# A change to a kernel

A Trainium2 kernel in raw Bass. Each change is traced through the code before it is run; then its result is given, and at the end why.

## The inputs

From the reference program:

~~~python
D_MODEL = 1024
BATCH = 1
SEQ = 256
DEPTH = 2
GRID_W = 64
CTX_LEN = 256
D_INNER = 2 * D_MODEL
SSD_WIDTH = D_INNER // 2
SSD_HEAD_DIM = 64
SSD_HEADS = SSD_WIDTH // SSD_HEAD_DIM
SSD_GROUPS = 2
SSD_STATE = 128
SSD_TAPS = 5
SSD_CHUNK = 128
CONF_WIDTH = D_INNER // 4
CONF_TAPS = 31
SC_WIDTH = D_INNER // 4
SC_TAPS = 3
D_FF = 2816
N_MOD = 9
MACARON_WEIGHT = 0.5
EPS = 1e-6
GN = SSD_GROUPS * SSD_STATE
XBC_WIDTH = SSD_WIDTH + 2 * GN
SSD_IN = XBC_WIDTH + 2 * SSD_HEADS
IN_WIDTH = SSD_IN + SSD_WIDTH + 2 * CONF_WIDTH + 3 * SC_WIDTH
kernel_name = "hybrid_ssd_conformer_shortconv_dit_block"
_drawn_inputs = setup_inputs
def setup_inputs(seed: int = 0) -> dict:
    key = jax.random.key(seed)
    ks = iter(jax.random.split(key, 32))
    nrm = lambda shape, s: jax.random.normal(next(ks), shape, jnp.float32) * s
    L = DEPTH
    dt0 = jnp.exp(jax.random.uniform(next(ks), (L, 2, SSD_HEADS), jnp.float32, np.log(1e-3), np.log(1e-1)))
    return {
        'x': nrm((BATCH, SEQ, D_MODEL), 1.0),
        'c': nrm((BATCH, D_MODEL), 1.0),
        'ctx': nrm((BATCH, CTX_LEN, D_MODEL), 1.0),
        'c_ctx': nrm((D_MODEL,), 1.0),
        'w_mod': nrm((L, D_MODEL, N_MOD * D_MODEL), D_MODEL ** -0.5),
        'b_mod': nrm((L, N_MOD * D_MODEL), 0.02),
        'norm_pre': 1.0 + nrm((L, 3, D_MODEL), 0.05),
        'norm_post': 1.0 + nrm((L, 3, D_MODEL), 0.05),
        'ffn_w_gate': nrm((L, 2, D_MODEL, D_FF), D_MODEL ** -0.5),
        'ffn_w_up': nrm((L, 2, D_MODEL, D_FF), D_MODEL ** -0.5),
        'ffn_w_down': nrm((L, 2, D_FF, D_MODEL), D_FF ** -0.5),
        'w_in': nrm((L, D_MODEL, IN_WIDTH), D_MODEL ** -0.5),
        'ssd_conv_w': nrm((L, SSD_TAPS, XBC_WIDTH), SSD_TAPS ** -0.5),
        'ssd_conv_b': nrm((L, XBC_WIDTH), 0.02),
        'ssd_dt_bias': dt0 + jnp.log(-jnp.expm1(-dt0)),
        'ssd_a_log': jnp.log(jax.random.uniform(next(ks), (L, 2, SSD_HEADS), jnp.float32, 1.0, 16.0)),
        'ssd_d': 1.0 + nrm((L, SSD_HEADS), 0.1),
        'ssd_norm': 1.0 + nrm((L, SSD_WIDTH), 0.05),
        'conf_conv_w': nrm((L, CONF_TAPS, CONF_WIDTH), CONF_TAPS ** -0.5),
        'conf_conv_b': nrm((L, CONF_WIDTH), 0.02),
        'conf_ln_g': 1.0 + nrm((L, CONF_WIDTH), 0.05),
        'conf_ln_b': nrm((L, CONF_WIDTH), 0.02),
        'sc_conv_w': nrm((L, SC_TAPS, SC_WIDTH), SC_TAPS ** -0.5),
        'sc_conv_b': nrm((L, SC_WIDTH), 0.02),
        'w_out': nrm((L, D_INNER, D_MODEL), D_INNER ** -0.5),
    }
def setup_inputs(seed=0):
    import zlib
    import numpy as np
    out = dict(_drawn_inputs(seed))
    spreads = {}
    factors = {'ssd_conv_b': 7.398,
     'ssd_d': 6.263,
     'ssd_norm': 3.129,
     'conf_conv_b': 8.0,
     'conf_ln_g': 5.852,
     'conf_ln_b': 35.163,
     'sc_conv_b': 7.854,
     'ctx': 4.19}
    for name, (base, spread) in spreads.items():
        noise = np.random.default_rng([zlib.crc32(name.encode()), seed]).standard_normal(out[name].shape)
        drawn = base * np.exp(spread * noise) if base else spread * noise
        out[name] = jnp.asarray(drawn.astype(out[name].dtype))
    for name, factor in factors.items():
        out[name] = (out[name] * factor).astype(out[name].dtype)
    return out
~~~

## The kernel

This version passes the check below. Parts that the changes do not touch are left out, as marked.

~~~python
from contextlib import ExitStack
import concourse.bass as bass
from concourse import mybir
F32 = mybir.dt.float32
F32R = mybir.dt.float32r
BF16 = mybir.dt.bfloat16
ALU = mybir.AluOpType
ACT = mybir.ActivationFunctionType
P = 128
CTX = 256
TOK = 512
TT = TOK // P
# ... lines 13 to 17 left out
class Signal:
    def __init__(self, sem):
        self.sem, self.base, self.count = sem, 0, 0
    def inc(self, n=1):
        self.count += n
        return self.sem
    def at(self, k):
        return k + self.base if not isinstance(k, int) or k > 0 else self.base
    def landed(self, k):
        return 16 * k + self.base
    def own(self, but=0):
        return self.count - but
class Kern:
    def end_phase(self, split_ahead=True):
        for s in self.signals:
            s.base = s.count
# ... lines 34 to 51 stand in the diff
    return w[k0 * P:(k0 + kn) * P, bass.ds(c0, 2 * P)].rearrange("(k p) n -> p k n", p=P)
def load_panel(K, sp, slot, src, kn):
    sp.dma_start(K.raw[:, slot, 0:kn, :], src).then_inc(K.raw_full[slot].inc(16), 16)
# ... lines 55 to 57 left out
    ins = K.nc.scalar.activation(K.wh[:, half, 0:kn, :], K.raw[:, slot, 0:kn, half * P:half * P + P],
                                 ACT.Copy)
# ... lines 60 to 62 left out
    ins = K.nc.vector.tensor_tensor(K.wl[:, half, 0:kn, :], K.raw[:, slot, 0:kn, half * P:half * P + P],
                                    r32(K.wh[:, half, 0:kn, :]), ALU.subtract)
# ... lines 65 to 68 left out
    for half in range(2):
        ins = K.nc.scalar.activation(K.wh[:, half, :, :], K.raw[:, 0, :, half * P:half * P + P], ACT.Copy)
        ins.then_inc(K.hi_done.inc(), 1)
def split_ahead_dve(K, dve):
    for half in range(2):
        dve.wait_ge(K.hi_done.sem, K.hi_done.own(1 - half))
        ins = K.nc.vector.tensor_tensor(K.wl[:, half, :, :], K.raw[:, 0, :, half * P:half * P + P],
                                        r32(K.wh[:, half, :, :]), ALU.subtract)
        ins.then_inc(K.lo_done.inc(), 1)
def product_half(K, pe, bank, half, kn, xh, xl, tok, first, last, nth, ready=None, after_k=None):
    t0, tn = tok
# ... lines 80 to 86 left out
        ins = K.nc.tensor.matmul(bank[:, 0:tn], K.wl[:, half, k, :], h, start=False, stop=last and k == kn - 1)
# ... lines 88 to 91 left out
    t0, tn = tok
# ... lines 93 to 95 left out
        for half, k in ((0, step), (1, step - behind)):
# ... lines 97 to 105 left out
def load_mod(K, sp, w_mod, q, panel):
    sp.wait_ge(K.mod_lo.sem, K.mod_lo.at(2 * panel))
    sp.dma_start(K.raw_mod[:, :, :], panel_src(w_mod, 0, 8, P * q)).then_inc(K.mod_full.inc(16), 16)
def mod_hi(K, act, h, parity, panel):
    act.wait_ge(K.mod_full.sem, K.mod_full.landed(panel + 1))
    act.wait_ge(K.mod_mm.sem, K.mod_mm.at(h))
    ins = K.nc.scalar.activation(K.mod_split[:, 0], K.raw_mod[:, :, parity * P:parity * P + P], ACT.Copy)
    ins.then_inc(K.mod_hi_done.inc(), 1)
def mod_lo(K, dve, h, parity):
    dve.wait_ge(K.mod_hi_done.sem, K.mod_hi_done.at(h + 1))
# ... lines 116 to 149 stand in the diff
    for t in range(tok[1] // P):
        ins = K.nc.tensor.matmul(K.bank[5][:, t:t + 1], src[:, t * P:t * P + P], K.ones[:, 0:1],
                                 start=j == 0 and t == 0, stop=j == n - 1, skip_group_check=True)
    ins.then_inc(K.stat_done.inc(), 1)
def rstd_dve(K, dve, tok, width, stats, nth):
    n = tok[1] // P
    dve.wait_ge(K.stat_done.sem, K.stat_done.at(stats))
    ins = K.nc.vector.tensor_scalar(K.ms[:, 0:n], K.bank[5][:, 0:n], 1.0 / width, EPS, ALU.mult, ALU.add)
    ins.then_inc(K.dve_step.inc(), 1)
    dve.wait_ge(K.dve_step.sem, K.dve_step.own())
    K.nc.vector.reciprocal(K.ms[:, 0:n], K.ms[:, 0:n]).then_inc(K.ms_ready.inc(), 1)
    dve.wait_ge(K.rstd_ready.sem, K.rstd_ready.at(nth))
    ins = K.nc.vector.tensor_tensor(
        K.diag[:, 0:n, :], K.ident[:, :].unsqueeze(1).to_broadcast([P, n, P]),
        K.rstd[:, 0:n].unsqueeze(2).to_broadcast([P, n, P]), ALU.mult)
# ... lines 165 to 172 left out
    ins = K.nc.tensor.matmul(K.bank[6][:, 0:n], K.ones[:, :],
                             K.diag[:, 0:n // P, :].rearrange("p t n -> p (t n)"), start=True, stop=True)
    ins.then_inc(K.rb_ready.inc(), 1)
def next_rms_act(K, act, tok, stats, nth):
    t0, tn = tok
# ... lines 178 to 180 left out
        ins = K.nc.scalar.activation(K.sq[:, j % 2, 0:tn], K.res[:, j, t0:t0 + tn], ACT.Square)
# ... lines 182 to 189 left out
def prenorm_act(K, act, layer, which, tok, un_buf, uh):
    t0, tn = tok
    for j in range(8):
        un = un_buf[:, j % 2, :]
        act.wait_ge(K.un_ready.sem, K.un_ready.at(j + 1))
        for s in range(2):
            if s * CTX >= t0:
                a = s * CTX - t0
                ins = K.nc.scalar.activation(un[:, a:a + CTX], un[:, a:a + CTX], ACT.Identity, scale=K.gain[:, j, s:s + 1],
                                             bias=K.mod[:, layer, 24 * which + j, s:s + 1])
# ... lines 200 to 202 left out
def prenorm_dve(K, dve, layer, which, tok, un_buf, uh, ul):
    t0, tn = tok
# ... lines 205 to 207 left out
        ins = nc.vector.tensor_tensor(un_buf[:, j % 2, 0:tn], K.res[:, j, t0:t0 + tn], K.bank[6][:, 0:tn], ALU.mult)
# ... lines 209 to 211 left out
    dve.wait_ge(K.dve_step.sem, K.dve_step.own())
    g = K.par[:, layer, 0, 72 + 8 * which:80 + 8 * which].unsqueeze(2).to_broadcast([P, 8, 2])
    nc.vector.tensor_tensor(K.gain[:, :, :], K.gain[:, :, :], g, ALU.mult).then_inc(K.dve_step.inc(), 1)
    dve.wait_ge(K.dve_step.sem, K.dve_step.own())
    normed(0)
    for j in range(8):
# ... lines 218 to 220 left out
        ins = nc.vector.tensor_tensor(ul[:, j, t0:t0 + tn], un_buf[:, j % 2, 0:tn], r32(uh[:, j, t0:t0 + tn]), ALU.subtract)
        ins.then_inc(K.ul_ready.inc(), 1)
def post_gain_dve(K, dve, layer, which, weight):
    nc = K.nc
    gate = K.mod[:, layer, 8 * (3 * which + 2):8 * (3 * which + 3), :]
    nc.vector.tensor_scalar(K.pgain[:, :, :], gate, weight, None, ALU.mult).then_inc(K.dve_step.inc(), 1)
    dve.wait_ge(K.dve_step.sem, K.dve_step.own())
    g = K.par[:, layer, 0, 96 + 8 * which:104 + 8 * which].unsqueeze(2).to_broadcast([P, 8, 2])
    nc.vector.tensor_tensor(K.pgain[:, :, :], K.pgain[:, :, :], g, ALU.mult).then_inc(K.pgain_ready.inc(), 1)
def post_tile_act(K, act, bank, j, tok, y, stats):
    t0, tn = tok
    if stats + j >= 2:
        act.wait_ge(K.stat_done.sem, K.stat_done.at(stats + j - 1))
# ... lines 234 to 240 left out
def residual_dve(K, dve, tok, y, stats, nth, norm_follows):
    t0, tn = tok
# ... lines 243 to 245 left out
    def add(tiles):
# ... lines 247 to 267 left out
    t0, tn = tok
    for j in range(POOL_TILES):
        pool.wait_ge(K.yr_ready.sem, K.yr_ready.at(j + 1))
        ins = K.nc.gpsimd.tensor_tensor(K.res[:, j, t0:t0 + tn], K.res[:, j, t0:t0 + tn], y[:, j, 0:tn], ALU.add)
        ins.then_inc(K.res_ready.inc(), 1)
def residual_rms_act(K, act, tok, y, nth):
    t0, tn = tok
# ... lines 275 to 279 left out
        ins = K.nc.scalar.activation(y[:, j, 0:tn], K.res[:, j, t0:t0 + tn], ACT.Square)
# ... lines 281 to 285 left out
def residual_rms_pe(K, pe, tok, y, nth):
    for i in range(4):
        pe.wait_ge(K.pair_ready.sem, K.pair_ready.at(i + 1))
        for t in range(tok[1] // P):
            ins = K.nc.tensor.matmul(K.bank[5][:, t:t + 1], y[:, 2 * i, t * P:t * P + P], K.ones[:, 0:1],
                                     start=i == 0 and t == 0, stop=i == 3, skip_group_check=True)
# ... lines 292 to 304 stand in the diff
        self.last = [p == max(q for q in range(len(order)) if order[q][0] == order[p][0]) for p in range(len(order))]
    def src(self, p):
        pair, part = self.order[p]
        return panel_src(self.w, self.kstart[part], self.parts[part], 2 * P * pair), self.parts[part]
    def sp(self, sp, following):
        K = self.K
# ... lines 311 to 321 left out
    def pe(self, pe, bank_free, before, ready):
        K, n = self.K, 0
        for p, (pair, part) in enumerate(self.order):
            k0 = self.kstart[part]
            for half in range(2):
# ... lines 327 to 332 left out
                product_half(K, pe, K.bank[2 * (pair % 2) + half], half, self.parts[part], lambda k: self.xh(k0 + k),
                             lambda k: self.xl(k0 + k), self.xtok, self.first[p], self.last[p], self.halves + n,
# ... lines 335 to 348 stand in the diff
        if self.norm_follows:
            residual_rms_pe(K, pe, self.tok, self.y, self.norms + 1)
    def act(self, act, skip=0):
        K = self.K
        for n in range(2 * self.n_panels + 2):
# ... lines 354 to 360 stand in the diff
            if n >= 2 and self.last[p - 1]:
                j = 2 * self.order[p - 1][0] + half
                act.wait_ge(K.half_done.sem, K.half_done.at(self.halves + n - 1))
# ... lines 364 to 368 left out
    def dve(self, dve, skip=0):
        K = self.K
        for n in range(2 * self.n_panels + 2):
            p, half, h = n // 2, n % 2, self.mod_h + n
            if skip <= n < 2 * self.n_panels:
# ... lines 374 to 392 stand in the diff
    w_gate, w_up, w_down = K.w_gate[layer, ff], K.w_up[layer, ff], K.w_down[layer, ff]
    w_mod = K.w_mod[mod_layer] if mod_layer is not None else None
    t0, tn = tok
    FT = K.d_ff // P
    pairs = FT // 2
    with ExitStack() as mem:
        tag = f"{layer}{which}"
# ... lines 400 to 415 stand in the diff
        def _(sp):
            def next_panels(i, gate, up):
                sp.wait_ge(K.lo_done.sem, K.lo_done.at(4 * i + 2))
                load_panel(K, sp, 0, *gate)
                if mods_loop:
                    load_mod(K, sp, w_mod, mod_q + 4 * i + 2, 2 * i + 1)
                sp.wait_ge(K.lo_done.sem, K.lo_done.at(4 * i + 4))
# ... lines 423 to 429 stand in the diff
            next_panels(pairs - 1, out.src(0), out.src(1))
            out.sp(sp, following)
        @block.tensor
        def _(pe):
            def trip(i, first):
                for half in range(4):
# ... lines 436 to 439 left out
                    elif not (first and half == 1):
# ... lines 441 to 451 stand in the diff
                pe.wait_ge(read.sem, read.at(FT))
            def hidden_there(n):
                if n in (0, 4):
                    pe.wait_ge(K.hl_done.sem, K.hl_done.at(16 if n == 0 else FT))
# ... lines 456 to 458 left out
            residual_pool(K, pool, tok, y)
# ... lines 460 to 468 stand in the diff
                act.wait_ge(K.prod_done.sem, K.prod_done.at(2 * i + j - 1))
                nc.scalar.activation(sil[:, j, 0:tn], K.bank[j][:, 0:tn], ACT.Silu).then_inc(K.silu_done.inc(), 1)
            def mod(i, n):
                if mods_loop:
                    mod_hi(K, act, 4 * i + n, n % 2, 2 * i + n // 2)
            def trip(i, first, last):
                if not first:
# ... lines 476 to 482 stand in the diff
                weight_hi(K, act, i, 1, 1, 8, 4 * i + 3)
                mod(i, 2)
                silu(i, 1)
                if not last:
                    weight_hi(K, act, i + 1, 0, 0, 8, 4 * i + 4)
# ... lines 488 to 500 stand in the diff
            prenorm_dve(K, dve, layer, which, tok, sil, uh, ul)
# ... lines 502 to 528 stand in the diff
                mod(i, 2, first)
                if not last:
                    weight_lo(K, dve, 0, 0, 8, 4 * i + 4)
                else:
# ... lines 533 to 547 stand in the diff
class ScanPlan:
    def __init__(self, last):
        self.seqs = (0, 1)
        self.with_y = {0: not last, 1: True}
        self.states = {0: [(0, 0), (1, 0), (1, 1), (0, 1)], 1: [(0, 0), (1, 1)]}
    @staticmethod
    def prev(seq, c, d):
        first = c == 0 if d == 0 else c == 1
# ... lines 556 to 572 left out
NH = len(HALVES)
# ... lines 574 to 590 left out
def mix_in(K, M, layer, last, following):
# ... lines 592 to 596 left out
    with ExitStack() as mem:
        def sb(name, shape, dt=F32):
            return mem.enter_context(nc.sbuf_tensor(f"{name}_{layer}", shape, dt))
# ... lines 600 to 605 left out
        with ExitStack() as early:
            def sb_early(name, shape, dt=F32):
                return early.enter_context(nc.sbuf_tensor(f"{name}_{layer}", shape, dt))
# ... lines 609 to 634 left out
        par = K.par[:, layer]
# ... lines 636 to 639 left out
        def _(sp):
            src = K.w_in[layer][:, DT0:DT0 + 32].rearrange("(k p) n -> p k n", p=P)
            sp.dma_start(wdt[:, :, :], src).then_inc(K.dtw_in.inc(16), 16)
            for p in range(NH // 2):
                panel = w_in_panel(K, layer, p + 2) if p + 2 < NH // 2 else following[p + 2 - NH // 2]
# ... lines 645 to 1150 left out
def mix_out(K, M, layer, last, following):
    nc = K.nc
    tok = LATENT if last else FULL
    t0, tn = tok
    with ExitStack() as mem:
        def sb(name, shape, dt=F32):
            return mem.enter_context(nc.sbuf_tensor(f"{name}_{layer}", shape, dt))
# ... lines 1158 to 1164 stand in the diff
        @block.sync
        def _(sp):
# ... lines 1167 to 1199 left out
        def _(dve):
            def normed(j):
                z = M.xbc[:, j, t0:t0 + tn]
                nc.vector.tensor_tensor(z, z, K.bank[6][:, 0:tn], ALU.mult).then_inc(K.yn_ready.inc(), 1)
            for i in range(8):
# ... lines 1205 to 1211 stand in the diff
            dve.wait_ge(K.rb_ready.sem, K.rb_ready.at(1))
            normed(0)
# ... lines 1214 to 1225 left out
def mixer(K, layer, last, following):
    nc = K.nc
    M = Kern()
    with ExitStack() as mem:
        def sb(name, shape, dt=F32):
            return mem.enter_context(nc.sbuf_tensor(f"{name}_{layer}", shape, dt))
# ... lines 1232 to 1237 left out
PACKS = 3
def param_rows(K, layer):
    I = K.inputs
    rows = lambda ap: ap.rearrange("(a p) -> a p", p=P)
# ... lines 1242 to 1255 left out
PACK_ROWS = (120, 124, 108)
def opening(K, following):
    nc, I = K.nc, K.inputs
    L = K.layers
    with ExitStack() as mem:
        xt = mem.enter_context(nc.sbuf_tensor("xt", [P, TT, 8 * P], F32))
        pr = mem.enter_context(nc.sbuf_tensor("pr", [P, L * PACKS, P], F32))
# ... lines 1263 to 1268 stand in the diff
            panel = K.raw[:, h // 2] if h < 4 else stage[:, h // 2 - 2]
            return panel[:, :, h % 2 * P:h % 2 * P + P]
        @block.sync
        def _(sp):
            sp.dma_start(cr[0:8, :], I["c_ctx"].rearrange("(a p) -> a p", p=P)).then_inc(K.cond_in.inc(16), 16)
            sp.dma_start(cr[8:16, :], I["c"][0].rearrange("(a p) -> a p", p=P)).then_inc(K.cond_in.inc(16), 16)
            for pack, row, src in param_rows(K, 0)[1::2]:
                sp.dma_start(pr[row:row + src.shape[0], pack, :], src).then_inc(K.params_in.inc(16), 16)
# ... lines 1277 to 1285 left out
            for layer in range(L):
                row = I["ssd_d"][layer].rearrange("(o h) -> o h", o=1).to_broadcast([P, 16])
                sp.dma_start(K.dload[:, layer, :], row).then_inc(K.small_in.inc(16), 16)
                for src, dst in ((I["ssd_dt_bias"], K.dtb), (I["ssd_a_log"], K.alog)):
                    row = src[layer].rearrange("(o d) h -> o (d h)", o=1).to_broadcast([P, 32])
# ... lines 1291 to 1295 left out
        def _(pool):
            def select(out, pattern, base, mult, op, fill, after):
                pool.wait_ge(K.const_step.sem, after)
                return nc.gpsimd.affine_select(out=out, in_=out, compare_op=op, fill=fill, base=base,
                                               pattern=pattern, channel_multiplier=mult)
            nc.gpsimd.memset(K.ones[:, :], 1.0).then_inc(K.const_step.inc(), 1)
            nc.gpsimd.memset(K.ident[:, :], 0.0).then_inc(K.const_step.inc(), 1)
            nc.gpsimd.memset(K.tri[:, 0, :], 1.0).then_inc(K.const_step.inc(), 1)
            nc.gpsimd.memset(K.tri[:, 1, :], 1.0).then_inc(K.const_step.inc(), 1)
            nc.gpsimd.memset(K.mask[:, 0, :], 0.0).then_inc(K.const_step.inc(), 1)
# ... lines 1306 to 1318 stand in the diff
        @block.tensor
        def _(pe):
            def params(layer):
                for n in range(PACKS):
                    rows = PACK_ROWS[n]
# ... lines 1324 to 1326 left out
                    if at >= 2:
                        pe.wait_ge(K.turned.sem, K.turned.at(at))
                    ins = nc.tensor.transpose(K.bank[1 + at % 2][:, 0:rows], pr[0:rows, at, :], K.ident[0:rows, 0:rows])
# ... lines 1330 to 1339 stand in the diff
            params(0)
            pe.wait_ge(K.cond_ready.sem, K.cond_ready.at(1))
            mods(0)
            pe.wait_ge(K.x_in.sem, K.x_in.at(16 * TT))
            for j in range(8):
                if j >= 4:
                    pe.wait_ge(K.res_ready.sem, K.res_ready.at(j - 3))
                elif j == 0:
                    pe.wait_ge(K.turned.sem, K.turned.at(1 + PACKS))
# ... lines 1349 to 1351 left out
            next_rms_pe(K, pe, FULL, 0, 1)
            pe.wait_ge(K.params_late.sem, K.params_late.at(16 * (L - 1) * len(param_rows(K, 0))))
# ... lines 1354 to 1360 stand in the diff
                for n in range(PACKS):
                    rows, at = PACK_ROWS[n], layer * PACKS + n
                    act.wait_ge(K.turn.sem, K.turn.at(2 + at + (8 if layer else 0)))
                    ins = nc.scalar.activation(K.par[:, layer, n, 0:rows], K.bank[1 + at % 2][:, 0:rows], ACT.Copy)
                    ins.then_inc(K.turned.inc(), 1)
            def mods(first):
                for h in range(first, first + 8):
                    full = K.raw_full[h // 2] if h < 4 else K.stage_full[h // 2 - 2]
                    act.wait_ge(full.sem, full.landed(1))
                    act.wait_ge(K.mod_mm.sem, K.mod_mm.at(h - 3))
                    ins = nc.scalar.activation(split[:, h % 4, 0], raw_mod(h), ACT.Copy)
                    ins.then_inc(K.mod_hi_done.inc(), 1)
            for pack, row, src in param_rows(K, 0)[0::2]:
                act.dma_start(pr[row:row + src.shape[0], pack, :], src).then_inc(K.params_in.inc(16), 16)
# ... lines 1375 to 1385 stand in the diff
            for j in range(8):
                act.wait_ge(K.turn.sem, K.turn.at(2 + PACKS + j))
                nc.scalar.activation(K.res[:, j, :], K.bank[j % 4][:, :], ACT.Copy).then_inc(K.res_ready.inc(), 1)
# ... lines 1389 to 1391 left out
            mods(8)
            split_ahead_act(K, act)
# ... lines 1394 to 1400 stand in the diff
            for h in range(16):
                if h == 8:
                    next_rms_dve(K, dve, FULL, 0, 1)
# ... lines 1404 to 1417 stand in the diff
                d = K.dload[h, :, :].rearrange("p l (j two) -> p l two j", two=2)[:, :, half, :]
                nc.vector.tensor_copy(K.dskip[h, :, :], d).then_inc(K.small_seen.inc(), 1)
    K.end_phase()
def closing(K):
    nc = K.nc
    with ExitStack() as mem:
        ot = mem.enter_context(nc.sbuf_tensor("ot", [P, 2, 8 * P], F32))
        block = mem.enter_context(nc.Block(no_gpsimd_drain=True))
        @block.tensor
        def _(pe):
            pe.wait_ge(K.res_ready.sem, K.res_ready.own())
# ... lines 1429 to 1448 left out
def hybrid_block(nc, inputs, out):
    K = Kern()
    K.nc, K.inputs, K.out = nc, inputs, out
    K.layers = inputs["w_mod"].shape[0]
    K.d_ff = inputs["ffn_w_gate"].shape[3]
    K.w_mod, K.w_gate, K.w_up, K.w_down = (inputs[n] for n in ("w_mod", "ffn_w_gate", "ffn_w_up", "ffn_w_down"))
    K.w_in, K.w_out = inputs["w_in"], inputs["w_out"]
    assert inputs["w_mod"].shape[1] == 8 * P and K.d_ff % (2 * P) == 0 and 16 * P < K.d_ff <= 24 * P
    L = K.layers
    with ExitStack() as ctx:
        def sb(name, shape, dt=F32):
            return ctx.enter_context(nc.sbuf_tensor(name, shape, dt))
        K.signals = []
        def signal(name):
            K.signals.append(Signal(ctx.enter_context(nc.semaphore(name))))
            return K.signals[-1]
        K.a_exp = signal("a_exp")
        K.act_read = signal("act_read")
        K.act_step = signal("act_step")
        K.b_ready = signal("b_ready")
        K.b_turned = signal("b_turned")
        K.cb_mm = signal("cb_mm")
        K.cb_ready = signal("cb_ready")
        K.cent_ready = signal("cent_ready")
        K.cond_in = signal("cond_in")
        K.cond_ready = signal("cond_ready")
        K.const_step = signal("const_step")
        K.conv_done = signal("conv_done")
        K.cum_read = signal("cum_read")
        K.cum_ready = signal("cum_ready")
        K.decay_ready = signal("decay_ready")
        K.diag_ready = signal("diag_ready")
        K.diff_ready = signal("diff_ready")
        K.dt_abs = signal("dt_abs")
        K.dt_exp = signal("dt_exp")
        K.dt_ln = signal("dt_ln")
        K.dt_out = signal("dt_out")
        K.dt_raw = signal("dt_raw")
        K.dt_ready = signal("dt_ready")
        K.dt_u = signal("dt_u")
        K.dtw_hi = signal("dtw_hi")
        K.dtw_in = signal("dtw_in")
        K.dtw_ready = signal("dtw_ready")
        K.dve_read = signal("dve_read")
        K.dve_step = signal("dve_step")
        K.e_ready = signal("e_ready")
        K.g_ready = signal("g_ready")
        K.half_done = signal("half_done")
        K.hh_done = signal("hh_done")
        K.hi_done = signal("hi_done")
        K.hl_done = signal("hl_done")
        K.ln_ready = signal("ln_ready")
        K.lo_done = signal("lo_done")
        K.m_ready = signal("m_ready")
        K.mean_ready = signal("mean_ready")
        K.mod_evac = signal("mod_evac")
        K.mod_fold = signal("mod_fold")
        K.mod_hi_done = signal("mod_hi_done")
        K.mod_lo = signal("mod_lo")
        K.mod_mm = signal("mod_mm")
        K.mod_row = signal("mod_row")
        K.mod_row_hi = signal("mod_row_hi")
        K.ms_ready = signal("ms_ready")
        K.off_mm = signal("off_mm")
        K.off_used = signal("off_used")
        K.pads_zero = signal("pads_zero")
        K.params_in = signal("params_in")
        K.params_late = signal("params_late")
        K.pgain_ready = signal("pgain_ready")
        K.prod_done = signal("prod_done")
        K.rb_ready = signal("rb_ready")
        K.res_ready = signal("res_ready")
        K.res_tail = signal("res_tail")
        K.yr_ready = signal("yr_ready")
        K.square_ready = signal("square_ready")
        K.pair_ready = signal("pair_ready")
        K.rstd_ready = signal("rstd_ready")
        K.silu_done = signal("silu_done")
        K.small_in = signal("small_in")
        K.small_seen = signal("small_seen")
        K.sq_ready = signal("sq_ready")
# ... lines 1530 to 1560 left out
        K.sq = sb("sq", [P, 2, TOK])
        K.diag = K.sq[:, 0, :].rearrange("p (t n) -> p t n", n=P)
# ... lines 1563 to 1571 stand in the diff
        K.identb = sb("identb", [P, P], BF16)
# ... lines 1573 to 1605 left out
~~~

## The check

Each version is built for the chip and then run in the instruction-level simulator with its race detector on. The run must end, and the outputs must be finite and agree with the reference within bounds. A version can fail by a data race, a semaphore race, a deadlock, NaN or inf, wrong values, a read of memory that it has not written, or a refusal by the build. The simulator fills memory that was never written with NaN and refuses most reads of bytes that still belong to an earlier tile.

## Change 1, to the kernel above

~~~diff
--- before.py
+++ after.py
@@ -34,18 +34,6 @@
         if split_ahead:
             for s in (self.hi_done, self.lo_done):
                 s.base -= 2
-    def loop(self, eng, first, end):
-        return CountedLoop(self, eng, first, end)
-class CountedLoop:
-    def __init__(self, K, eng, first, end):
-        self.K, self.trips, self.fori = K, end - first, eng.Fori(first, end)
-    def __enter__(self):
-        self.before = [s.count for s in self.K.signals]
-        return self.fori.__enter__()
-    def __exit__(self, *exc):
-        for s, b in zip(self.K.signals, self.before):
-            s.count += (s.count - b) * (self.trips - 1)
-        return self.fori.__exit__(*exc)
 def r32(ap):
     return ap.bitcast(F32)
 def panel_src(w, k0, kn, c0):
@@ -116,34 +104,42 @@
     ins = K.nc.vector.tensor_tensor(K.mod_split[:, 1], K.raw_mod[:, :, parity * P:parity * P + P],
                                     r32(K.mod_split[:, 0]), ALU.subtract)
     ins.then_inc(K.mod_lo.inc(), 1)
-def mod_mm(K, pe, h, parity, panel, split):
+COND_AT = P - 4
+def mod_mm(K, pe, h, split, group, group_h):
     pe.wait_ge(K.mod_lo.sem, K.mod_lo.at(h + 1))
-    pe.wait_ge(K.mod_row.sem, K.mod_row.at(panel))
+    if h == group_h and group:
+        pe.wait_ge(K.mod_row.sem, K.mod_row.at(group))
+    row, parity = 4 * ((h - group_h) // 2), h % 2
     for k in range(8):
-        cond = K.cond[:, 4 * k:4 * k + P]
+        cond = K.cond[:, COND_AT + P * k - row:COND_AT + P * k - row + P]
         out = K.bank[4][:, parity * 2 * P:(parity + 1) * 2 * P].rearrange("p (w n) -> p w n", w=2)
-        ins = K.nc.tensor.matmul(out, cond, split[:, :, k, :], start=k == 0, stop=k == 7)
+        ins = K.nc.tensor.matmul(out, cond, split[:, :, k, :], start=h == group_h and k == 0, stop=True, skip_group_check=True)
     ins.then_inc(K.mod_mm.inc(), 1)
-def mod_row(K, dve, panel):
-    dve.wait_ge(K.mod_mm.sem, K.mod_mm.at(2 * panel + 2))
-    dve.wait_ge(K.mod_fold.sem, K.mod_fold.at(panel))
-    parts = K.bank[4][0:4, :].rearrange("p (t w n) -> p w t n", w=2, n=P)
+def mod_rows_dve(K, dve, h, group):
+    dve.wait_ge(K.mod_mm.sem, K.mod_mm.at(h + 1))
+    dve.wait_ge(K.mod_fold.sem, K.mod_fold.at(group))
+    parts = K.bank[4][:, :].rearrange("p (t w n) -> p w t n", w=2, n=P)
     rows = K.rows[:, :].rearrange("p (t n) -> p t n", n=P)
     K.nc.vector.tensor_copy(rows, parts[:, 0]).then_inc(K.mod_row_hi.inc(), 1)
-    dve.wait_ge(K.mod_row_hi.sem, K.mod_row_hi.at(panel + 1))
+    dve.wait_ge(K.mod_row_hi.sem, K.mod_row_hi.at(group + 1))
     K.nc.vector.tensor_tensor(rows, rows, parts[:, 1], ALU.add).then_inc(K.mod_row.inc(), 1)
-def mod_fold(K, pe, panel):
-    pe.wait_ge(K.mod_row.sem, K.mod_row.at(panel + 1))
-    pe.wait_ge(K.mod_evac.sem, K.mod_evac.at(panel))
+def mod_turn_pe(K, pe, group):
+    pe.wait_ge(K.mod_row.sem, K.mod_row.at(group + 1))
+    pe.wait_ge(K.mod_evac.sem, K.mod_evac.at(2 * group))
     for t in range(2):
-        ins = K.nc.tensor.matmul(K.bank[7][:, 2 * t:2 * t + 2], K.rows[:, t * P:t * P + P], K.fold[:, :],
-                                 start=True, stop=True)
+        ins = K.nc.tensor.transpose(K.bank[7][:, t * P:t * P + P], K.rows[:, t * P:t * P + P], K.ident[:, :])
     ins.then_inc(K.mod_fold.inc(), 1)
-def mod_out(K, dve, layer, q, panel):
-    dve.wait_ge(K.mod_fold.sem, K.mod_fold.at(panel + 1))
-    bias = K.par[:, layer, 0, bass.ds(q, 2)].unsqueeze(2).to_broadcast([P, 2, 2])
-    ins = K.nc.vector.tensor_tensor(K.mod[:, layer, bass.ds(q, 2), :],
-                                    K.bank[7][:, 0:4].rearrange("p (q s) -> p q s", s=2), bias, ALU.add)
+def mod_out_dve(K, dve, layer, q, panels, group):
+    dve.wait_ge(K.mod_fold.sem, K.mod_fold.at(group + 1))
+    turned = K.bank[7][:, 0:2 * P].rearrange("p (t j i) -> p t j i", t=2, i=4)[:, :, 0:panels, :]
+    out = K.mod[:, layer, q:q + 2 * panels, :].rearrange("p (j t) s -> p t j s", t=2)
+    bias = K.par[:, layer, 0, q:q + 2 * panels].rearrange("p (j t) -> p t j", t=2)
+    for t in range(2):
+        ins = K.nc.vector.tensor_tensor(out[:, t], turned[:, t, :, 0:2], bias[:, t].unsqueeze(2).to_broadcast([P, panels, 2]), ALU.add)
+    ins.then_inc(K.mod_evac.inc(), 1)
+    dve.wait_ge(K.mod_evac.sem, K.mod_evac.at(2 * group + 1))
+    for t in range(2):
+        ins = K.nc.vector.tensor_tensor(out[:, t], out[:, t], turned[:, t, :, 2:4], ALU.add)
     ins.then_inc(K.mod_evac.inc(), 1)
 def stats_pe(K, pe, src, tok, j, n, nth):
     pe.wait_ge(K.sq_ready.sem, K.sq_ready.at(nth + 1))
@@ -292,13 +288,14 @@
         ins.then_inc(K.stat_done.inc(), 1)
     rstd_pe(K, pe, tok, nth)
 class OutProduct:
-    def __init__(self, K, w, parts, order, xh, xl, tok, xtok, y, halves, panels, stats, norms, norm_follows, mods=0,
+    def __init__(self, K, w, parts, order, xh, xl, tok, xtok, y, halves, panels, stats, norms, norm_follows, gain, mods=0,
                  mod_h=0, mod_layer=0, mod_q=0):
         self.K, self.w, self.parts, self.xh, self.xl, self.tok, self.xtok, self.y = K, w, parts, xh, xl, tok, xtok, y
         self.order = order
         self.halves, self.panels, self.stats, self.norms = halves, panels, stats, norms
         self.mods, self.mod_h, self.mod_layer, self.mod_q = mods, mod_h, mod_layer, mod_q
-        self.norm_follows = norm_follows
+        self.norm_follows, self.gain = norm_follows, gain
+        self.mod_group = 1 if mod_h else 0
         self.kstart = [sum(parts[:n]) for n in range(len(parts))]
         self.n_panels = len(order)
         self.first = [p == min(q for q in range(len(order)) if order[q][0] == order[p][0]) for p in range(len(order))]
@@ -335,14 +332,14 @@
                              ready.get(n))
                 h = self.mod_h + n
                 if n < self.mods:
-                    mod_mm(K, pe, h, half, h // 2, K.mod_split)
-                if half == 1 and 2 <= h and n <= self.mods:
-                    mod_fold(K, pe, h // 2 - 1)
+                    mod_mm(K, pe, h, K.mod_split, self.mod_group, self.mod_h)
+                if n == 0 and self.mod_group:
+                    mod_turn_pe(K, pe, 0)
                 if self.last[p] and pair >= 1:
                     stats_pe(K, pe, K.sq[:, half, :], self.tok, j - 2, 8, self.stats + j - 2)
+                if self.mods and n == min(self.mods + 1, 2 * self.n_panels - 1):
+                    mod_turn_pe(K, pe, self.mod_group)
                 n += 1
-        if self.mods:
-            mod_fold(K, pe, (self.mod_h + self.mods) // 2 - 1)
         for j in (6, 7):
             stats_pe(K, pe, K.sq[:, j % 2, :], self.tok, j, 8, self.stats + j)
         rstd_pe(K, pe, self.tok, self.norms)
@@ -354,7 +351,7 @@
             p, half, h = n // 2, n % 2, self.mod_h + n
             if skip <= n < 2 * self.n_panels:
                 weight_hi(K, act, self.panels + p // 2, p % 2, half, self.parts[self.order[p][1]], self.halves + n)
-            if n == 0:
+            if n == 2:
                 act.wait_ge(K.pgain_ready.sem, K.pgain_ready.at(1))
             if 1 <= n <= self.mods:
                 mod_hi(K, act, h - 1, 1 - half, (h - 1) // 2)
@@ -374,19 +371,19 @@
                 weight_lo(K, dve, p % 2, half, self.parts[self.order[p][1]], self.halves + n)
             if 1 <= n <= self.mods:
                 mod_lo(K, dve, h - 1, 1 - half)
-            if half == 1 and h - 1 >= 2 and n <= self.mods + 1 and self.mods:
-                mod_row(K, dve, (h - 1) // 2 - 1)
-            if 1 <= n <= self.mods:
-                if half == 1 and (h - 1) // 2 >= 2:
-                    self.mod_out(dve, (h - 1) // 2 - 2)
+            if n == 0 and self.mod_group:
+                mod_rows_dve(K, dve, self.mod_h - 1, 0)
+            if n == 1:
+                if self.mod_group:
+                    mod_out_dve(K, dve, self.mod_layer, self.mod_q - self.mod_h, self.mod_h // 2, 0)
+                self.gain(dve)
+            if self.mods and n == self.mods + 1:
+                mod_rows_dve(K, dve, self.mod_h + self.mods - 1, self.mod_group)
         if self.mods:
-            for back in (2, 1):
-                self.mod_out(dve, (self.mod_h + self.mods) // 2 - back)
+            mod_out_dve(K, dve, self.mod_layer, self.mod_q, self.mods // 2, self.mod_group)
         residual_dve(K, dve, self.tok, self.y, self.stats + 8, self.norms, self.norm_follows)
         if self.norm_follows:
             residual_rms_dve(K, dve, self.tok, self.stats + 8, self.norms + 1)
-    def mod_out(self, dve, panel):
-        mod_out(self.K, dve, self.mod_layer, self.mod_q + 2 * panel - self.mod_h, panel)
 def feed_forward(K, layer, which, tok, mod_layer, mod_q, mods_loop, mods_down, following):
     nc = K.nc
     ff = which // 2
@@ -400,16 +397,19 @@
         if mods_loop or mods_down:
             K.raw_mod = mem.enter_context(nc.sbuf_tensor("raw_mod" + tag, [P, 8, 2 * P], F32))
             K.mod_split = mem.enter_context(nc.sbuf_tensor("mod_split" + tag, [P, 2, 8, P], F32R))
+            K.rows = mem.enter_context(nc.sbuf_tensor("mod_rows" + tag, [P, 2 * P], F32))
         hh = mem.enter_context(nc.sbuf_tensor("hh" + tag, [P, FT, tn], F32R))
+        with ExitStack() as under:
+            hf = under.enter_context(nc.sbuf_tensor("hf" + tag, [P, FT, tn], F32))
         hl = mem.enter_context(nc.sbuf_tensor("hl" + tag, [P, FT, tn], F32R))
         with ExitStack() as up_mem:
             uh = up_mem.enter_context(nc.sbuf_tensor("uh" + tag, [P, 8, TOK], F32R))
             ul = up_mem.enter_context(nc.sbuf_tensor("ul" + tag, [P, 8, TOK], F32R))
             sil = up_mem.enter_context(nc.sbuf_tensor("sil" + tag, [P, 2, TOK], F32))
-            hf = up_mem.enter_context(nc.sbuf_tensor("hf" + tag, [P, 2, TOK], F32))
         y = mem.enter_context(nc.sbuf_tensor("y" + tag, [P, 8, TOK], F32))
         out = OutProduct(K, w_down, (8, 8, FT - 16), [(pair, part) for pair in range(4) for part in range(3)], lambda k: hh[:, k, :], lambda k: hl[:, k, :], tok, (0, tn), y,
-                         4 * pairs, pairs, 0, 1, bool(following), mods_down, 4 * pairs if mods_loop else 0, mod_layer,
+                         4 * pairs, pairs, 0, 1, bool(following),
+                         lambda dve: post_gain_dve(K, dve, layer, which, 0.5), mods_down, 4 * pairs if mods_loop else 0, mod_layer,
                          mod_q + (4 * pairs if mods_loop else 0))
         block = mem.enter_context(nc.Block(no_gpsimd_drain=True))
         @block.sync
@@ -423,7 +423,7 @@
                 load_panel(K, sp, 1, *up)
             if mods_loop:
                 load_mod(K, sp, w_mod, mod_q, 0)
-            with K.loop(sp, 0, pairs - 1) as i:
+            for i in range(pairs - 1):
                 next_panels(i, (panel_src(w_gate, 0, 8, 2 * P * i + 2 * P), 8), (panel_src(w_up, 0, 8, 2 * P * i + 2 * P), 8))
                 if mods_loop:
                     load_mod(K, sp, w_mod, mod_q + 4 * i + 4, 2 * i + 2)
@@ -441,11 +441,9 @@
                         product_half(K, pe, K.bank[half], half % 2, 8, lambda k: uh[:, k, :], lambda k: ul[:, k, :], tok,
                                      True, True, 4 * i + half)
                     if mods_loop:
-                        mod_mm(K, pe, 4 * i + half, half % 2, 2 * i + half // 2, K.mod_split)
-                        if half % 2 and not (first and half == 1):
-                            mod_fold(K, pe, 2 * i - 1 + half // 2)
+                        mod_mm(K, pe, 4 * i + half, K.mod_split, 0, 0)
             trip(0, True)
-            with K.loop(pe, 1, pairs) as i:
+            for i in range(1, pairs):
                 trip(i, False)
             def bank_free(pair):
                 read = (K.silu_done, K.prod_done)[pair]
@@ -460,9 +458,9 @@
         @block.scalar
         def _(act):
             prenorm_act(K, act, layer, which, tok, sil, uh)
-            def hidden_hi(f, at):
+            def hidden_hi(f):
                 act.wait_ge(K.prod_done.sem, K.prod_done.at(f + 1))
-                ins = nc.scalar.activation(hh[:, bass.ds(f, 1), :].rearrange("p a n -> p (a n)"), hf[:, at, 0:tn], ACT.Copy)
+                ins = nc.scalar.activation(hh[:, f, :], hf[:, f, :], ACT.Copy)
                 ins.then_inc(K.hh_done.inc(), 1)
             def silu(i, j):
                 act.wait_ge(K.half_done.sem, K.half_done.at(4 * i + j + 1))
@@ -476,7 +474,7 @@
                     weight_hi(K, act, i, 0, 1, 8, 4 * i + 1)
                 mod(i, 0)
                 if not first:
-                    hidden_hi(2 * i - 1, 1)
+                    hidden_hi(2 * i - 1)
                 weight_hi(K, act, i, 1, 0, 8, 4 * i + 2)
                 mod(i, 1)
                 silu(i, 0)
@@ -488,13 +486,13 @@
                 else:
                     weight_hi(K, act, pairs, 0, 0, out.parts[0], 4 * pairs)
                 mod(i, 3)
-                hidden_hi(2 * i, 0)
+                hidden_hi(2 * i)
             trip(0, True, False)
-            with K.loop(act, 1, pairs - 1) as i:
+            for i in range(1, pairs - 1):
                 trip(i, False, False)
             trip(pairs - 1, False, True)
             weight_hi(K, act, pairs, 0, 1, out.parts[0], 4 * pairs + 1)
-            hidden_hi(FT - 1, 1)
+            hidden_hi(FT - 1)
             out.act(act, skip=2)
         @block.vector
         def _(dve):
@@ -502,27 +500,21 @@
             def product(i, j):
                 dve.wait_ge(K.silu_done.sem, K.silu_done.at(2 * i + j + 1))
                 dve.wait_ge(K.half_done.sem, K.half_done.at(4 * i + 2 + j + 1))
-                ins = nc.vector.tensor_tensor(hf[:, j, 0:tn], sil[:, j, 0:tn], K.bank[2 + j][:, 0:tn], ALU.mult)
+                ins = nc.vector.tensor_tensor(hf[:, 2 * i + j, :], sil[:, j, 0:tn], K.bank[2 + j][:, 0:tn], ALU.mult)
                 ins.then_inc(K.prod_done.inc(), 1)
-            def hidden_lo(f, at):
+            def hidden_lo(f):
                 dve.wait_ge(K.hh_done.sem, K.hh_done.at(f + 1))
-                h = bass.ds(f, 1)
-                ins = nc.vector.tensor_tensor(hl[:, h, :].rearrange("p a n -> p (a n)"), hf[:, at, 0:tn],
-                                              r32(hh[:, h, :]).rearrange("p a n -> p (a n)"), ALU.subtract)
+                ins = nc.vector.tensor_tensor(hl[:, f, :], hf[:, f, :], r32(hh[:, f, :]), ALU.subtract)
                 ins.then_inc(K.hl_done.inc(), 1)
             def mod(i, n, first):
                 if mods_loop:
                     mod_lo(K, dve, 4 * i + n, n % 2)
-                    if n == 2 or n == 0 and not first:
-                        mod_row(K, dve, 2 * i - 1 + n // 2)
-                    if n % 2 == 0 and not first:
-                        mod_out(K, dve, mod_layer, mod_q + 2 * (2 * i - 2 + n // 2), 2 * i - 2 + n // 2)
             def trip(i, first, last):
                 if not first:
                     weight_lo(K, dve, 0, 1, 8, 4 * i + 1)
                 mod(i, 0, first)
                 if not first:
-                    hidden_lo(2 * i - 1, 1)
+                    hidden_lo(2 * i - 1)
                 weight_lo(K, dve, 1, 0, 8, 4 * i + 2)
                 mod(i, 1, first)
                 weight_lo(K, dve, 1, 1, 8, 4 * i + 3)
@@ -533,15 +525,14 @@
                     weight_lo(K, dve, 0, 0, out.parts[0], 4 * pairs)
                 mod(i, 3, first)
                 product(i, 0)
-                hidden_lo(2 * i, 0)
+                hidden_lo(2 * i)
                 product(i, 1)
             trip(0, True, False)
-            with K.loop(dve, 1, pairs - 1) as i:
+            for i in range(1, pairs - 1):
                 trip(i, False, False)
             trip(pairs - 1, False, True)
             weight_lo(K, dve, 0, 1, out.parts[0], 4 * pairs + 1)
-            hidden_lo(FT - 1, 1)
-            post_gain_dve(K, dve, layer, which, 0.5)
+            hidden_lo(FT - 1)
             out.dve(dve, skip=2)
     K.end_phase(bool(following))
 CHUNKS = 2
@@ -1158,7 +1149,8 @@
         xh, xl = sb("out_xh", [P, 16, TOK], F32R), sb("out_xl", [P, 16, TOK], F32R)
         y = sb("mix_y", [P, 8, TOK])
         out = OutProduct(K, K.w_out[layer], (8, 8), MIX_ORDER, lambda k: xh[:, k, :], lambda k: xl[:, k, :],
-                         tok, tok, y, 0, 0, 8, 2, True)
+                         tok, tok, y, 0, 0, 8, 2, True,
+                         lambda dve: post_gain_dve(K, dve, layer, 1, 1.0))
         block = mem.enter_context(nc.Block(no_gpsimd_drain=True))
         gain = K.par[:, layer, 2, 100:108]
         conv = lambda i: (M.yc if i < GRP_T else M.ys)[:, i % GRP_T, t0:t0 + tn]
@@ -1205,7 +1197,6 @@
                 dve.wait_ge(K.xh_ready.sem, K.xh_ready.at(i + 1))
                 ins = nc.vector.tensor_tensor(xl[:, 8 + i, t0:t0 + tn], conv(i), r32(xh[:, 8 + i, t0:t0 + tn]), ALU.subtract)
                 ins.then_inc(K.xl_ready.inc(), 1)
-            post_gain_dve(K, dve, layer, 1, 1.0)
             weight_lo(K, dve, 1, 0, 8, 2)
             rstd_dve(K, dve, tok, 8 * P, 8, 1)
             weight_lo(K, dve, 1, 1, 8, 3)
@@ -1263,6 +1254,7 @@
         cr = mem.enter_context(nc.sbuf_tensor("cr", [16, P], F32))
         stage = mem.enter_context(nc.sbuf_tensor("stage", [P, 6, 8, 2 * P], F32))
         split = mem.enter_context(nc.sbuf_tensor("mod_split", [P, 4, 2, 8, P], F32R))
+        K.rows = mem.enter_context(nc.sbuf_tensor("mod_rows", [P, 2 * P], F32))
         block = mem.enter_context(nc.Block(no_gpsimd_drain=True))
         x_tiles = [I["ctx"][0, t * P:(t + 1) * P, :] for t in range(2)] + [I["x"][0, t * P:(t + 1) * P, :] for t in range(2)]
         def raw_mod(h):
@@ -1306,13 +1298,10 @@
             nc.gpsimd.memset(K.mask[:, 1, :], 0.0).then_inc(K.const_step.inc(), 1)
             nc.gpsimd.memset(K.identb[:, :], 0.0).then_inc(K.const_step.inc(), 1)
             nc.gpsimd.memset(K.cond[:, :].bitcast(F32), 0.0).then_inc(K.const_step.inc(), 1)
-            nc.gpsimd.memset(K.fold[:, :], 0.0).then_inc(K.const_step.inc(), 1)
             n = K.const_step.count
             line = [[-1, P]]
             select(K.ident[:, :], line, 0, 1, ALU.not_equal, 1.0, n).then_inc(K.const_step.inc(), 1)
             select(K.identb[:, :], line, 0, 1, ALU.not_equal, 1.0, n).then_inc(K.const_step.inc(), 1)
-            select(K.fold[:, :], [[-1, 2]], 0, 1, ALU.not_equal, 1.0, n).then_inc(K.const_step.inc(), 1)
-            select(K.fold[:, :], [[-1, 2]], -2, 1, ALU.not_equal, 1.0, n + 3).then_inc(K.const_step.inc(), 1)
             for d, (step, mult) in enumerate((([[1, P]], -1), (line, 1))):
                 select(K.tri[:, d, :], step, 0, mult, ALU.is_ge, 0.0, n).then_inc(K.const_step.inc(), 1)
                 select(K.mask[:, d, :], step, 0, mult, ALU.is_ge, NEG, n).then_inc(K.const_step.inc(), 1)
@@ -1330,10 +1319,8 @@
                     ins.then_inc(K.turn.inc(), 1)
             def mods(first):
                 for h in range(first, first + 8):
-                    mod_mm(K, pe, h, h % 2, h // 2, split[:, h % 4])
-                    if h % 2 and h > 1:
-                        mod_fold(K, pe, h // 2 - 1)
-            pe.wait_ge(K.const_step.sem, K.const_step.at(17))
+                    mod_mm(K, pe, h, split[:, h % 4], 0, 0)
+            pe.wait_ge(K.const_step.sem, K.const_step.at(14))
             pe.wait_ge(K.cond_in.sem, K.cond_in.at(32))
             nc.tensor.transpose(K.bank[0][:, 0:16], cr[:, :], K.ident[0:16, 0:16]).then_inc(K.turn.inc(), 1)
             pe.wait_ge(K.params_in.sem, K.params_in.at(16 * len(param_rows(K, 0))))
@@ -1354,7 +1341,7 @@
             for layer in range(1, L):
                 params(layer)
             mods(8)
-            mod_fold(K, pe, 7)
+            mod_turn_pe(K, pe, 0)
         @block.scalar
         def _(act):
             def params(layer):
@@ -1375,11 +1362,11 @@
             for t in range(TT):
                 act.dma_start(xt[:, t, :], x_tiles[t]).then_inc(K.x_in.inc(16), 16)
             act.wait_ge(K.turn.sem, K.turn.at(1))
-            act.wait_ge(K.const_step.sem, K.const_step.at(17))
+            act.wait_ge(K.const_step.sem, K.const_step.at(14))
             ins = nc.scalar.activation(K.condf[:, :, :], K.bank[0][:, 0:16].rearrange("p (s k) -> p k s", k=8), ACT.Silu)
             ins.then_inc(K.act_step.inc(), 1)
             act.wait_ge(K.act_step.sem, K.act_step.own())
-            cond = K.cond[:, 0:32].rearrange("p (k c) -> p k c", c=4)
+            cond = K.cond[:, COND_AT:COND_AT + 8 * P].rearrange("p (k c) -> p k c", c=P)
             nc.scalar.activation(cond[:, :, 0:2], K.condf[:, :, :], ACT.Copy).then_inc(K.turned.inc(), 1)
             params(0)
             mods(0)
@@ -1394,7 +1381,7 @@
         @block.vector
         def _(dve):
             dve.wait_ge(K.turned.sem, K.turned.at(1))
-            cond = K.cond[:, 0:32].rearrange("p (k c) -> p k c", c=4)
+            cond = K.cond[:, COND_AT:COND_AT + 8 * P].rearrange("p (k c) -> p k c", c=P)
             ins = nc.vector.tensor_tensor(cond[:, :, 2:4], K.condf[:, :, :], r32(cond[:, :, 0:2]), ALU.subtract)
             ins.then_inc(K.cond_ready.inc(), 1)
             dve.wait_ge(K.turned.sem, K.turned.at(1 + PACKS))
@@ -1404,14 +1391,9 @@
                 dve.wait_ge(K.mod_hi_done.sem, K.mod_hi_done.at(h + 1))
                 ins = nc.vector.tensor_tensor(split[:, h % 4, 1], raw_mod(h), r32(split[:, h % 4, 0]), ALU.subtract)
                 ins.then_inc(K.mod_lo.inc(), 1)
-                if h % 2 == 0 and h >= 2:
-                    mod_row(K, dve, h // 2 - 1)
-                if h % 2 == 0 and h >= 4:
-                    mod_out(K, dve, 0, h - 4, h // 2 - 2)
-            mod_row(K, dve, 7)
+            mod_rows_dve(K, dve, 15, 0)
             split_ahead_dve(K, dve)
-            for panel in (6, 7):
-                mod_out(K, dve, 0, 2 * panel, panel)
+            mod_out_dve(K, dve, 0, 0, 8, 0)
             dve.wait_ge(K.small_in.sem, K.small_in.at(16 * 3 * L))
             for half in range(2):
                 h = slice(64 * half, 64 * half + 64)
@@ -1563,9 +1545,7 @@
         K.par = sb("par", [P, L, PACKS, P])
         K.mod = sb("mod", [P, L, 72, 2])
         K.condf = sb("condf", [P, 8, 2])
-        K.cond = sb("cond", [P, 28 + P], F32R)
-        K.rows = sb("rows", [4, 2 * P])
-        K.fold = sb("fold", [4, 2])
+        K.cond = sb("cond", [P, COND_AT + 8 * P], F32R)
         K.gain, K.pgain = sb("gain", [P, 8, 2]), sb("pgain", [P, 8, 2])
         K.ms, K.rstd = sb("ms", [P, TT]), sb("rstd", [P, TT])
         K.ident, K.ones = sb("ident", [P, P]), sb("ones", [P, P])
~~~

### Trace

1. Hunks in order.
- `CountedLoop` goes; the loops become `range`.
- `mod_mm`, `mod_rows_dve`, `mod_turn_pe` and `mod_out_dve`: one accumulation group in bank 4 on 128 rows, two transposes into bank 7, two rounds of adds into `K.mod`. Among their semaphores are mod_row, mod_row_hi, mod_fold and mod_evac (now 2 per group).
- `OutProduct`: `gain` argument, `mod_group`, turns on PE at n=0 and at n=min(mods+1, 23), rows and outs on DVE, and the pgain wait on ACT moved from n=0 to n=2.
- `feed_forward`: `K.rows` per phase, `hf` of [P, FT, tn] opened and closed before `hl`, and hidden and product indices by f.
- `mix_out`: post gain moves into `out.dve`.
- `opening`: `K.rows`, fold removed, const_step 17 to 14, `K.cond` laid out with pitch P.
- `hybrid_block`: `K.cond` becomes 1148 wide, and rows and fold go.

2. Loop removal. `CountedLoop.__exit__` multiplied the increments made in the loop by the trips, and plain unrolling counts the same increments one by one. `at(k)` with an integer gives k + base for k > 0. Trip 1 of `range(1, pairs)` gives 4*1+half, and the last has i=10 with d_ff=2816, FT=22, pairs=11. The thresholds are unchanged.

3. Cond windows. The start is 124 + 128k - row, of length 128. At k=0 with row 84 (panel 21) it covers 40..168; at k=7 with row 0 it covers 1020..1148, the exact end. The nonzero columns 124+128k+c fall at window index row+c. The neighbour k-1 falls at row-128+c, which is negative for row up to 124, and k+1 falls past 127. Each panel therefore fills only its own four rows. The Pool memset covers all of `K.cond`, ACT writes columns 0:2 of each block and DVE 2:4, before `cond_ready`.

4. Are the written-bits of bank 4 right? Only `h == group_h and k == 0` starts. That write is parity 0, columns 0..255, on all 128 partitions. The PSUM page of the Trainium skill says such a write clears the bits of the whole 2 KiB bank on the quadrants written. So h=group_h+1 at columns 256..511 finds clear bits and overwrites, then accumulates. group_h is 0 or 44, both even. The second group's start waits `mod_row.at(1)`, incremented after DVE's last read of bank 4.

5. Fold replacement. Transposing the 128 by 128 rows gives bank7[n, 128t+4j+i] = rows[4j+i, 128t+n]. `turned` splits t, j=32, i=4; i 0:2 are the high parts and 2:4 the low ones. `out[:, t]`, `turned[:, t, :, 0:2]` and the broadcast bias are all [P, panels, 2], with a single PSUM input. For group 1, `mod_evac.at(2)` protects bank 7, since group 0 increments twice.

6. `opening`. The three removed Pool increments are the fold memset and two selects, and 17-3=14. `mods(8)` ends at h=15; `mod_rows_dve(15, 0)` waits mod_mm 16, PE turns, and `mod_out_dve(K, dve, 0, 0, 8, 0)` writes tiles 0..15. The printed instructions after it read dload, not `K.mod`.

7. `hf` under `hl`. Size is 22*512*4 = 45056 bytes in both dtypes. If `hl` takes the freed bytes, `hidden_lo(f)` writes element for element over what it reads. ACT's read of hf[f] ends before `hh_done`, which DVE waits at f+1. `product` writes each f once, before that. PE waits `hl_done`. In place is harmless here.

8. Space in the feed-forward: cond +3968, old rows and fold -1032, new rows +1024, old hf -4096 within the upper region. The net is -136 bytes there. The other phases' totals cannot be formed from the printed lines.

9. Is there a cycle at the start of `out`? PE n=0 runs its product, then mod_mm(44), which waits mod_lo 45 and mod_row 1. DVE n=0 does mod_rows on mod_mm 44, already issued in the loop; DVE n=1 does mod_lo(44), whose ACT half is at n=1 and needs only mod_mm 44. Then PE turns and DVE runs `mod_out_dve`. ACT first waits for pgain at n=2, after that. With mods=24 the PE turn at n=23 waits on DVE n=25, whose needs (mod_mm 24) PE has already met. No cycle appears.

10. What does the moved gain read? At n=1 the DVE code is `mod_out_dve(K, dve, self.mod_layer, self.mod_q - self.mod_h, self.mod_h // 2, 0)` and then `self.gain(dve)`. The caller's lines are left out. However, opening fills only layer 0 tiles 0..15, and `gate = K.mod[:, layer, 8 * (3 * which + 2):8 * (3 * which + 3), :]` for which=0 is tiles 16..23. These must come from that layer's first feed-forward, so mod_q is 16 with 22 panels: tiles 16..59.

11. Follow the DVE queue there. The first round of adds (t=0, 1) increments mod_evac to 1, and DVE waits `mod_evac.at(2 * group + 1)` = 1. The second round writes `out[:, t]` for t=0 (even tiles) and t=1 (odd tiles), and the last increments mod_evac to 2. No DVE wait for 2 follows. The next instruction is `nc.vector.tensor_scalar(K.pgain[:, :, :], gate, weight, None, ALU.mult)`, which reads tiles 16..23, both parities. `post_gain_dve` opens with no wait; its only one, on `dve_step.own()`, comes after this read.

12. Does DVE order alone cover it? The VectorE page of the Trainium skill states that the drain between two Vector instructions does not make a same-engine read after write safe, and reports stale reads without a semaphore. `mod_evac.at(2)` is waited only by PE at `mod_turn_pe` for group 1, which does not hold the DVE read. In the old text `post_gain_dve` came after `hidden_lo(FT - 1)`, long after the adds for tiles 16..23 with several semaphore waits between; the move removed that distance.

13. Other places. In `mix_out` the gate was written in an earlier block, so the moved gain reads settled data. In phases whose mods belong to the next layer the addresses differ. ACT's pgain wait at n=2 precedes the first post tile, which also begins at n=2.

14. Weighing. Layout, bits, counts and progress hold. The fault is the unordered DVE write of `K.mod` tiles 16..23 followed at once by the read in `post_gain_dve`, present on every schedule of the first feed-forward. The forecast is that the race detector will report this pair. A detector taking DVE order as completion would let it through, but the added wait on mod_evac between the two add rounds suggests otherwise.

Verdict before the run: it fails with a data race (chance of passing: 10 in 100).

### Result

The version failed with a data race.

~~~text
RaceCondition: Single-core race (core 0)
READ(mod) without proper synchronization with prior op WRITE(mod) which is DVE instruction #186, but this READ is only synchronized with DVE instructions through #185.
Prior Instruction I-3905 : DVE TensorTensor wait:S[mod_evac]>=3 out=[dt.float32@mod_set+32:[[288, 128], [4, 22], [1, 2]]] in=[dt.float32@mod_set+32:[[288, 128], [4, 22], [1, 2]], dt.float32@bank7_set+2:[[512, 128], [4, 22], [1, 2]]] op=AluOpType.add 
Current Instruction I-3907 : DVE TensorScalarPtr out=[dt.float32@pgain_set:[[16, 128], [1, 16]]] in=[dt.float32@mod_set+32:[[288, 128], [1, 16]], 0.5] op0=AluOpType.mult reverse0=False op1=AluOpType.bypass reverse1=False apply_transpose=False is_tensor_scalar_addr=False is_scalar_tensor_tensor=False is_tensor_tensor_scan=False negate_second_output=False  update:S[dve_step]++1
~~~

## Trying a fix

Steps 11 and 12 found this: I-3905 (DVE #186, waiting `mod_evac` >= 3, base 2 plus 1) adds into even tiles of `mod`, and I-3907 reads them into `pgain`. DVE must wait for count 2 of the group; ending `mod_out_dve` with that wait covers every later DVE reader.

~~~diff
--- before.py
+++ after.py
@@ -142,4 +142,5 @@
         ins = K.nc.vector.tensor_tensor(out[:, t], out[:, t], turned[:, t, :, 2:4], ALU.add)
     ins.then_inc(K.mod_evac.inc(), 1)
+    dve.wait_ge(K.mod_evac.sem, K.mod_evac.at(2 * group + 2))
 def stats_pe(K, pe, src, tok, j, n, nth):
     pe.wait_ge(K.sq_ready.sem, K.sq_ready.at(nth + 1))
~~~

The second round's last add raises `mod_evac` to 2 * group + 2, so the new wait holds `post_gain_dve` until both parities are written. DVE itself makes that increment before waiting, so no cycle arises, and no count or space changes. The remaining risk is a fault in later phases that this early stop hid, chiefly the second group's turn, but the printed waits there look complete. Chance of passing: 85 in 100.

The patched version passed the check.

The run confirms that one wait for the group's second increment cures the fault; the patched version was not run on a chip. The wait stands at the end of every `mod_out_dve` call, so it also adds order in `opening`, where the DVE instructions printed after it do not read `K.mod`. A wait on `mod_evac` just before the read in `post_gain_dve` would serve as well. Nothing of the change is given up.

## Why change 1 failed

The deciding rule, shown by the message and stated on the VectorE page of the Trainium skill, is that DVE order does not make a read after a write safe. Before the change, PE's `mod_fold` waited `K.mod_evac.at(panel)` and DVE's next `mod_out` waited for that fold, so the adds into these tiles were covered long before the gate was read.

Chip harm is unclear. The page's measurements call an intervening op a remedy, and the t=1 add stands between the t=0 add and the read. For the t=1 add, the stale tail measured was about 32 bf16 columns, while this read takes the first 8 of its 44 elements.

The trace in hindsight. Steps 10 to 12 decided it. The message confirms step 10's inference about left-out lines, with offset 32 and 22 panels.

Step 9 is false in "needs only mod_mm 44": `mod_hi` also waits `K.mod_full.landed(panel + 1)`, here 23 loads. Step 13 is false in "which also begins at n=2" for `feed_forward`: with three parts per pair, `self.last[p - 1]` first holds at p=3, n=6. `MIX_ORDER` is not printed.

Step 12 is false in "the move removed that distance". The gain moved later, from before `out.dve` to its n=1. What removed the distance is that the adds into tiles 16..23, which `mod_out` made during the loop, now all come in `mod_out_dve` at n=1, directly before the gain.

Step 9's `mods=24` was a guess at an unprinted argument; with `mod_h` at 44, as in that step's `mod_mm(44)`, its "mod_mm 24" would be 68. The patched version's pass settles, for the simulator, the doubts about cycles, written-bits and cond windows.

To carry over. When a change to either side brings a Vector read closer behind Vector writes of the same bytes, check that a semaphore wait covers the last of those writes; a wait between two rounds of writes covers only the first round.
